# A change to a kernel

A Trainium2 kernel in raw Bass. Each change is traced through the code before it is run; then its result is given, and at the end why.

## The inputs

From the reference program:

~~~python
D_MODEL = 2048
BATCH = 1
SEQ = 256
DEPTH = 2
N_A = DEPTH // 2
N_B = DEPTH - N_A
POOL_WINDOWS = (2, 4, 8, 16)
N_POOL_GROUPS = len(POOL_WINDOWS)
POOL_GROUP = D_MODEL // N_POOL_GROUPS
N_HEADS = 16
QK_NOPE_DIM = 128
QK_ROPE_DIM = 64
QK_DIM = QK_NOPE_DIM + QK_ROPE_DIM
V_DIM = 128
Q_LORA_RANK = 512
KV_LORA_RANK = 512
ROPE_BASE = 10000.0
ATTN_SCALE = 1.0 / math.sqrt(QK_DIM)
Q_BLOCK = 128
FFN_MULT = 256
D_FF = ((8 * D_MODEL + 3 * FFN_MULT - 1) // (3 * FFN_MULT)) * FFN_MULT
NORM_EPS = 1e-6
POS_OFFSET_MAX = 4096
kernel_name = "yoco_pool_mla_hybrid"
_drawn_inputs = setup_inputs
def setup_inputs(seed: int = 0) -> dict:
    key = jax.random.key(seed)
    ks = jax.random.split(key, 24)
    f32 = jnp.float32
    def dense(k, shape, fan_in):
        return jax.random.normal(k, shape, f32) * (fan_in ** -0.5)
    def gain(k, shape):
        return 1.0 + 0.05 * jax.random.normal(k, shape, f32)
    x = jax.random.normal(ks[0], (BATCH, SEQ, D_MODEL), f32)
    positions = (jax.random.randint(ks[1], (BATCH, 1), 0, POS_OFFSET_MAX, dtype=jnp.int32)
                 + jnp.arange(SEQ, dtype=jnp.int32)[None, :])
    return {
        "x": x,
        "positions": positions,
        "pool_norm": gain(ks[2], (N_A, D_MODEL)),
        "pool_w": dense(ks[3], (N_A, N_POOL_GROUPS, POOL_GROUP, POOL_GROUP), POOL_GROUP),
        "pool_scale": gain(ks[4], (N_A, D_MODEL)),
        "kv_in_norm": gain(ks[5], (D_MODEL,)),
        "w_kv_a": dense(ks[6], (D_MODEL, KV_LORA_RANK + QK_ROPE_DIM), D_MODEL),
        "kv_latent_norm": gain(ks[7], (KV_LORA_RANK,)),
        "w_kv_b": dense(ks[8], (KV_LORA_RANK, N_HEADS * (QK_NOPE_DIM + V_DIM)), KV_LORA_RANK),
        "attn_norm": gain(ks[9], (N_B, D_MODEL)),
        "w_q_a": dense(ks[10], (N_B, D_MODEL, Q_LORA_RANK), D_MODEL),
        "q_latent_norm": gain(ks[11], (N_B, Q_LORA_RANK)),
        "w_q_b": dense(ks[12], (N_B, Q_LORA_RANK, N_HEADS * QK_DIM), Q_LORA_RANK),
        "w_o": dense(ks[13], (N_B, N_HEADS * V_DIM, D_MODEL), N_HEADS * V_DIM),
        "ffn_norm": gain(ks[14], (DEPTH, D_MODEL)),
        "w_gate": dense(ks[15], (DEPTH, D_MODEL, D_FF), D_MODEL),
        "w_up": dense(ks[16], (DEPTH, D_MODEL, D_FF), D_MODEL),
        "w_down": dense(ks[17], (DEPTH, D_FF, D_MODEL), D_FF),
        "final_norm": gain(ks[18], (D_MODEL,)),
    }
def setup_inputs(seed=0):
    import zlib
    import numpy as np
    out = dict(_drawn_inputs(seed))
    spreads = {}
    factors = {'kv_in_norm': 5.579, 'kv_latent_norm': 5.946, 'attn_norm': 8.0, 'q_latent_norm': 8.0}
    for name, (base, spread) in spreads.items():
        noise = np.random.default_rng([zlib.crc32(name.encode()), seed]).standard_normal(out[name].shape)
        drawn = base * np.exp(spread * noise) if base else spread * noise
        out[name] = __import__('jax').numpy.asarray(drawn.astype(out[name].dtype))
    for name, factor in factors.items():
        out[name] = (out[name] * factor).astype(out[name].dtype)
    return out
~~~

## The kernel

This version passes the check below. Parts that the changes do not touch are left out, as marked.

~~~python
from contextlib import ExitStack
import numpy as np
import concourse.bass as bass
from concourse import mybir
F32 = mybir.dt.float32
F32R = mybir.dt.float32r
I32 = mybir.dt.int32
ALU = mybir.AluOpType
ACT = mybir.ActivationFunctionType
P = 128
SEQ = 256
D_MODEL = 2048
D_FF = 5632
WINDOWS = (2, 4, 8, 16)
HEADS = 16
NOPE, ROPE, V_DIM = 128, 64, 128
# ... lines 17 to 19 left out
DT = D_MODEL // P
LT = LATENT // P
FH = D_FF // P // 2
GROUPS = len(WINDOWS)
GT = DT // GROUPS
PAD = max(WINDOWS)
HG = HEADS // 2
WARM_UP = 10
WEIGHT_SLOTS = 8
SPLIT_SLOTS = 4
TILES = 8
DTILES = FH // 2
COLS = 4 * P
LAST = D_MODEL // COLS
# ... lines 34 to 40 stand in the diff
C_FREQ = C_MASK + 2 * P
C_SIGN = C_FREQ + 1
C_COLS = C_SIGN + 1
SPILL = P + PAD
BAND_IN = SPILL + P
B_FIRST, B_SECOND, B_LOW, B_COLS = 0, SEQ, SEQ + P, SEQ + P + PAD
G_POOL, G_SCALE, G_KV, G_ATTN, G_FFN0, G_FFN1, G_FINAL, G_LKV, G_LQ, G_COLS = (
    0, DT, 2 * DT, 3 * DT, 4 * DT, 5 * DT, 6 * DT, 7 * DT, 7 * DT + LT, 7 * DT + 2 * LT)
def chunk_plan():
    chunks, tiles, c, t = {}, {}, 0, 0
    for name, nc_, nt in (
        ("pool", 2 * GROUPS, DT),
# ... lines 53 to 56 left out
    ):
        chunks[name], tiles[name] = c, t
        c, t = c + nc_, t + nt
    chunks["end"] = c
    return chunks, tiles
# ... lines 62 to 74 left out
def plus(n, i, per):
    return n if i is None else i * per + n
def trunk(nc, xT, positions, consts, bands, gains, pool_w, w_kv_a, w_k_pe, w_q_a, w_kv_k, w_kv_v, w_q_nope, w_q_pe,
          w_o, w_gate, w_up, w_down, w_last, final_gain, out):
    with ExitStack() as ctx:
        def sem(name):
            return ctx.enter_context(nc.semaphore(name))
# ... lines 82 to 84 left out
        raw = sb("raw", [P, WEIGHT_SLOTS, DTILES * P])
# ... lines 86 to 101 left out
        KB = 1024
# ... lines 103 to 111 left out
        x_square = at("x_square", [P, DT, SEQ], F32, pool_at)
        z = at("z", [P, 2, 2, 2, GT * P], F32R, pool_at)
        x_pool = at("x_pool", [P, DT, SEQ], F32, pool_at + 16 * KB)
        band_in = at("band_in", [P, GROUPS, BAND_IN], F32, pool_at + 32 * KB)
        band = at("band", [P, GROUPS, B_COLS], F32R, pool_at + 38 * KB)
# ... lines 117 to 134 left out
        y = at("y", [P, 2, D_MODEL], F32, region_at)
        gain_row = at("gain_row", [P, D_MODEL], F32, region_at + 16 * KB)
        last_stat = at("last_stat", [P, 2, LAST + 4], F32, region_at + 24 * KB)
        pos_i = at("pos_i", [P, SEQ], I32, scratch_at + 4 * KB + KB // 2)
        angle = at("angle", [P, SEQ], F32, scratch_at)
        turns = at("turns", [P, SEQ], F32, scratch_at + KB)
        def square_of(t):
            return (cross, sums)[t % 4 // 2][:, t % 2, :]
        def mix_bank(t):
            return t % GT if t < DT - GT else GT + t % GT
        def last_bank(q, s):
            return 4 + 2 * (q % 2) + s
# ... lines 147 to 152 stand in the diff
        hi_ready = sem("hi_ready")
        lo_ready = sem("lo_ready")
        chunks_used = sem("chunks_used")
        evacuated = sem("evacuated")
        xg_hi = sem("xg_hi")
        xg_ready = sem("xg_ready")
        cross_ready = sem("cross_ready")
# ... lines 160 to 163 left out
        act_ready = sem("act_ready")
        squares_added = sem("squares_added")
        stats_summed = sem("stats_summed")
        root_ready = sem("root_ready")
        rstd_ready = sem("rstd_ready")
        squares_ready = sem("squares_ready")
        quarter_ready = sem("quarter_ready")
        pool_gained = sem("pool_gained")
        square_made = sem("square_made")
        init_ready = sem("init_ready")
        band_landed = sem("band_landed")
        band_ready = sem("band_ready")
        z_hi = sem("z_hi")
        z_ready = sem("z_ready")
        mixed = sem("mixed")
        angle_ready = sem("angle_ready")
        table_ready = sem("table_ready")
        pos_landed = sem("pos_landed")
        lat_sum = sem("lat_sum")
        lat_scaled = sem("lat_scaled")
        lat_hi = sem("lat_hi")
# ... lines 185 to 214 left out
        y_done_v = sem("y_done_v")
        y_done_a = sem("y_done_a")
        stored = sem("stored")
# ... lines 218 to 224 left out
        @block.sync
        def _(sp):
            def load(n, src, i=None):
                before = n - WEIGHT_SLOTS
                if before >= CHUNK["up0"]:
                    sp.wait_ge(lo_ready, plus(made(before), i, BODY))
# ... lines 231 to 248 stand in the diff
            def ffn(layer, half):
                up, down = UPS[2 * layer + half], DOWNS[2 * layer + half]
                def up_body(b, i=None):
                    for c in range(BODY * b, BODY * (b + 1)):
                        of_up, part = c % 4 // 2, c % 2
                        if half == 0 and c < 4:
                            of_up, part = part, of_up
                        w = w_up if of_up else w_gate
                        row = ((layer * 2 + half) * FH + c // 4) * 2 + part
                        load(CHUNK[up] + c, w[plus(row, i, 4)], i)
                peel = 1 - half
                for b in range(peel):
                    up_body(b)
                with sp.Fori(0, FH // 2 - peel) as i:
                    up_body(peel, i)
                tiles = LAST_DT if (layer, half) == (1, 1) else DT
                with sp.Fori(0, tiles // 4) as i:
                    for c in range(BODY):
                        load(CHUNK[down] + c, w_down[plus((layer * 2 + half) * DT * 2 + c, i, BODY)], i)
            ffn(0, 0)
            ffn(0, 1)
            for c in range(2 * LT):
                load(CHUNK["qa"] + c, w_q_a[c])
            for c in range(2 * LT):
                load(CHUNK["kva"] + c, w_kv_a[c])
            for c in range(2):
                n = CHUNK["kpe"] + c
                sp.wait_ge(lo_ready, made(n - WEIGHT_SLOTS))
                sp.dma_start(raw[:, n % WEIGHT_SLOTS, 0:TILES * ROPE], w_k_pe[c]).then_inc(
                    landed[n % WEIGHT_SLOTS], 16)
            with sp.Fori(0, HG // 2) as i:
                for g in range(2):
                    for c, w in enumerate((w_q_pe, w_q_nope, w_kv_k, w_kv_v)):
                        load(CHUNK["heads"] + 4 * g + c, w[plus(g, i, 2)], i)
            with sp.Fori(0, DT // 4) as i:
                for c in range(BODY):
                    load(CHUNK["wo"] + c, w_o[plus(2 * (c % 4) + c // 4, i, BODY)], i)
            ffn(1, 0)
            ffn(1, 1)
# ... lines 288 to 298 stand in the diff
                s = n % SPLIT_SLOTS
                pe.matmul(ps[:, bank, :], w_hi[:, s, j * P:(j + 1) * P], moving, start=start, stop=False)
                return pe.matmul(ps[:, bank, 0:SEQ], w_lo[:, s, j * P:(j + 1) * P], moving[:, 0:SEQ],
                                 start=False, stop=stop)
            def product_one(n, j, bank, moving, start, stop):
                s = n % SPLIT_SLOTS
                dst = ps[:, bank, 0:SEQ]
                pe.matmul(dst, w_hi[:, s, j * P:(j + 1) * P], moving[:, 0:SEQ], start=start, stop=False)
                pe.matmul(dst, w_hi[:, s, j * P:(j + 1) * P], moving[:, SEQ:], start=False, stop=False)
                return pe.matmul(dst, w_lo[:, s, j * P:(j + 1) * P], moving[:, 0:SEQ], start=False, stop=stop)
# ... lines 309 to 311 left out
            def long_tile(n, t, operand, kts, i=None, per=0, each=None, product=product3):
                for c in range(2):
# ... lines 314 to 316 left out
                    for j in range(kts):
                        kt = c * kts + j
                        if each is not None:
# ... lines 320 to 322 left out
            def first_tiles(n, t, xg_before, chunks=range(4)):
                for c in chunks:
                    half, m = c // 2, c % 2
                    pe.wait_ge(lo_ready, made(n + c))
                    if half == 0:
# ... lines 328 to 331 left out
                    for j in range(TILES):
                        kt = half * TILES + j
# ... lines 334 to 338 left out
                pe.wait_ge(squares_added, squares_before(k + 1))
                pe.wait_ge(root_ready, k)
                pe.matmul(ps[:, STATS, 0:SEQ], ones[:, :], square_sum[:, :], start=True,
                          stop=True).then_inc(stats_summed, 1)
            pe.wait_ge(init_ready, INIT)
            for _ in range(WARM_UP):
# ... lines 345 to 363 stand in the diff
                mm.then_inc(stats_summed, 1)
            def mix(g):
                pe.wait_ge(z_ready, 2 * g + 2)
                for j in range(GT):
                    t = GT * g + j
                    if 4 <= t < 12:
                        pe.wait_ge(evacuated, t - 3)
                    bank = mix_bank(t)
                    first_hi, first_lo = (z[:, g % 2, 0, part, j * P:(j + 1) * P] for part in range(2))
                    second_hi, second_lo = (z[:, g % 2, 1, part, j * P:(j + 1) * P] for part in range(2))
                    pe.matmul(ps[:, bank, 0:SEQ], first_hi, band[:, g, B_FIRST:B_FIRST + SEQ], start=True, stop=False)
                    pe.matmul(ps[:, bank, 0:SPILL], first_lo, band[:, g, B_FIRST:B_FIRST + SPILL], start=False,
                              stop=False)
                    pe.matmul(ps[:, bank, 0:PAD], first_hi, band[:, g, B_LOW:B_LOW + PAD], start=False, stop=False)
                    pe.matmul(ps[:, bank, P:SEQ], second_hi, band[:, g, B_SECOND:B_SECOND + P], start=False,
                              stop=False)
                    pe.matmul(ps[:, bank, P:SEQ], second_lo, band[:, g, B_SECOND:B_SECOND + P], start=False,
                              stop=True).then_inc(mixed, 1)
            pool_product(0, 0)
            pool_product(0, 1)
            pool_product(1, 0)
            token_squares()
            pool_product(1, 1)
            pe.wait_ge(band_ready, 3)
# ... lines 388 to 393 stand in the diff
            mix(2)
            def ffn(layer, half, xg_before, stats):
                p = 2 * layer + half
                n0, t0 = CHUNK[UPS[p]], TILE[UPS[p]]
                peel = 0
                if half == 0:
                    peel = 1
                    if layer == 0:
                        first_tiles(n0, t0, xg_before, (0,))
                        mix(GROUPS - 1)
# ... lines 404 to 450 left out
            def value_part(g, i=None):
# ... lines 452 to 454 left out
                for m in range(2):
                    bank_free(t + m, i, 16)
                    dst = ps[:, (t + m) % 4, 0:2 * V_DIM]
                    for kt in range(LT):
# ... lines 459 to 462 left out
                        pe.matmul(dst, c_hi, wh, start=(kt == 0), stop=False)
                        pe.matmul(dst, c_hi, wl, start=False, stop=False)
                        mm = pe.matmul(dst, c_lo, wh, start=False, stop=(kt == LT - 1))
# ... lines 466 to 481 left out
            def scores(g, hh, i=None):
# ... lines 483 to 490 left out
                for qt in range(2):
                    nk = (qt + 1) * P
                    dst = ps[:, SCORES + hh, qt * P:qt * P + nk]
                    cols = slice(qt * P, (qt + 1) * P)
                    q_hi, q_lo = q_buf[:, b, hh, cols], q_buf[:, b, hh, SEQ + qt * P:SEQ + (qt + 1) * P]
                    k_hi, k_lo = k_buf[:, b, hh, 0:nk], k_buf[:, b, hh, SEQ:SEQ + nk]
                    pe.matmul(dst, q_hi, k_hi, start=True, stop=False)
                    pe.matmul(dst, q_hi, k_lo, start=False, stop=False)
                    pe.matmul(dst, q_lo, k_hi, start=False, stop=False)
                    both = qpe_buf[:, b, hh, cols]
                    pe.matmul(dst, both, kpe_hi[:, 0:nk], start=False, stop=False)
                    mm = pe.matmul(dst, both, kpe_lo[:, hh, 0:nk], start=False, stop=True)
# ... lines 503 to 509 left out
            def head_output(g, hh, i=None):
# ... lines 511 to 516 left out
                for kt in range(2):
                    v_hi = v_buf[:, b, kt, 0, hh * V_DIM:(hh + 1) * V_DIM]
                    v_lo = v_buf[:, b, kt, 1, hh * V_DIM:(hh + 1) * V_DIM]
                    cols = slice(0, 2 * P) if kt == 0 else slice(2 * P, 3 * P)
                    dst = ps[:, HEADS_OUT + hh, kt * P:SEQ]
# ... lines 522 to 525 left out
            def wo_part(c, i=None, each=None):
                n, t = CHUNK["wo"] + c, TILE["wo"] + 4 * (c // BODY) + c % 4
                half = c // 4 % 2
# ... lines 529 to 531 left out
                for j in range(TILES):
                    kt = half * TILES + j
                    if each is not None:
# ... lines 535 to 585 left out
            def residual(s):
                for j in range(COLS // P):
                    pe.matmul(ps[:, last_bank(LAST - 1, s), j * P:(j + 1) * P], x[:, LAST_DT + j, s * P:(s + 1) * P],
                              const[:, C_IDENT:C_IDENT + P], start=(j == 0), stop=False, is_transpose=True)
            def last_part(c, s):
                n = CHUNK["last"] + c
                w = n % SPLIT_SLOTS
                dst = ps[:, last_bank(LAST - 1, s), :]
                for j in range(KPC):
                    kt = KPC * c + j
                    hi, lo = (act[:, kt, part * SEQ + s * P:part * SEQ + (s + 1) * P] for part in range(2))
                    wh, wl = w_hi[:, w, j * COLS:(j + 1) * COLS], w_lo[:, w, j * COLS:(j + 1) * COLS]
                    pe.matmul(dst, hi, wh, start=False, stop=False)
                    pe.matmul(dst, hi, wl, start=False, stop=False)
                    mm = pe.matmul(dst, lo, wh, start=False, stop=(kt == FH - 1))
# ... lines 601 to 612 left out
            for c in range(both):
# ... lines 614 to 616 left out
                if c == 0:
                    pe.wait_ge(evacuated, t0 + LAST_DT)
                    turn(LAST - 2, last_bank(LAST - 2, 0))
# ... lines 620 to 626 left out
        def _(sc):
            def split(n, i=None):
# ... lines 629 to 631 left out
                src = raw[:, n % WEIGHT_SLOTS, 0:e]
                if CHUNK["kpe"] <= n < CHUNK["kpe"] + 2:
                    src = raw[:, n % WEIGHT_SLOTS, 0:TILES * ROPE].rearrange("p (k o c) -> p k o c", k=TILES, o=1)
                    src = src.broadcast_to([P, TILES, 2, ROPE])
                sc.wait_ge(landed[n % WEIGHT_SLOTS], plus(16 * (n // WEIGHT_SLOTS + 1), i, 16))
                if n >= CHUNK["up0"] + SPLIT_SLOTS:
                    sc.wait_ge(chunks_used, plus(n - SPLIT_SLOTS + 1, i, BODY))
                dst = w_hi[:, n % SPLIT_SLOTS, 0:e]
                if CHUNK["kpe"] <= n < CHUNK["kpe"] + 2:
                    dst = dst.rearrange("p (k o c) -> p k o c", k=TILES, o=2)
                nc.scalar.activation(dst, src, ACT.Copy).then_inc(hi_ready, 1)
            def root_of(k, features):
                sc.wait_ge(stats_summed, k)
                if k >= 2:
                    sc.wait_ge(rstd_ready, k - 1)
                nc.scalar.activation(root[:, :], ps[:, STATS, 0:SEQ], ACT.Sqrt, bias=eps[:, :],
                                     scale=1.0 / features).then_inc(root_ready, 1)
            def gained(t, tile_count, col, dst, i=None, per=0):
                sc.wait_ge(evacuated, plus(tile_count, i, per))
                nc.scalar.activation(dst[:, plus(t, i, per), 0:SEQ], x[:, plus(t, i, per), :], ACT.Identity,
                                     scale=gain[:, plus(col + t, i, per), :]).then_inc(xg_hi, 1)
# ... lines 653 to 666 stand in the diff
                    sc.wait_ge(mixed, GT * (g - 1))
                for s in range(2):
                    nc.scalar.activation(z[:, g % 2, s, 0, :], ps[:, 4 + 2 * (g % 2) + s, :], ACT.Identity,
                                         scale=tok_rstd[:, s, :]).then_inc(z_hi, 1)
            def group_gained(g):
                for t in range(GT * g, GT * g + GT):
                    gained(t, TILE["pool"] + t + 1, G_FFN0, xg)
            def group_squares(g):
                for t in range(GT * g, GT * g + GT):
                    if t >= 4:
                        sc.wait_ge(squares_added, t - 3)
# ... lines 678 to 688 stand in the diff
                                 scale=1.0 / D_MODEL).then_inc(root_ready, 1)
            sc.wait_ge(rstd_ready, 1)
            product_hi(0)
            pool_gain(3)
            product_hi(1)
            for g in range(GROUPS):
                group_gained(g)
# ... lines 696 to 699 left out
            def ffn_tile(p, f, splits, i=None):
# ... lines 701 to 703 left out
                nc.scalar.activation(cross[:, :, :], ps[:, bank:bank + 2, SEQ:], ACT.Copy).then_inc(cross_ready, 1)
# ... lines 705 to 709 left out
                nc.scalar.activation(act[:, plus(f, i, 2), 0:SEQ], product[:, :], ACT.Copy).then_inc(act_hi, 1)
                splits[2]()
            def ffn(layer, half, stats):
                p = 2 * layer + half
# ... lines 714 to 716 left out
                if stats is not None:
                    root_of(stats, D_MODEL)
# ... lines 719 to 731 left out
                def down(d, i=None):
                    split(n1 + 2 * d + SPLIT_SLOTS, i)
                    if half == 1 and layer == 0:
# ... lines 735 to 750 left out
            def lat_pair(name, m):
# ... lines 752 to 754 left out
                nc.scalar.activation(cross[:, :, :], ps[:, t % 4:t % 4 + 2, SEQ:], ACT.Copy).then_inc(cross_ready, 1)
            def lat_split(which, number, col):
                for t in range(LT):
                    if t % 2 == 0:
                        sc.wait_ge(lat_scaled, 2 * number + t // 2 + 1)
                    nc.scalar.activation(latent[:, which, t, 0:SEQ], lat_raw[:, t, :], ACT.Identity,
                                         scale=gain[:, col + t, :]).then_inc(lat_hi, 1)
            n0 = CHUNK["qa"]
            for w in range(3):
                split(n0 + w + SPLIT_SLOTS)
                xk_some(2)
                if w == 1:
                    root_of(3, D_MODEL)
# ... lines 768 to 786 left out
            def swap_halves(dst, src, done):
                for q in range(4):
                    nc.scalar.activation(dst[32 * q:32 * q + 32, :], src[32 * (q ^ 1):32 * (q ^ 1) + 32, :],
                                         ACT.Copy).then_inc(done, 1)
            root_of(5, LATENT)
            def key_hi():
                sc.wait_ge(key_turned, 1)
                nc.scalar.activation(kpe_hi[:, :], key_raw[:, :], ACT.Copy).then_inc(key_rope_hi, 1)
            def pair_hi(g, part, dst, i):
                n, t = CHUNK["heads"] + 4 * g + part, TILE["heads"] + 8 * g + 2 * part
                sc.wait_ge(chunks_used, plus(n + 1, i, BODY))
                nc.scalar.activation(dst[:, g % 2, :, 0:SEQ], ps[:, t % 4:t % 4 + 2, 0:SEQ],
                                     ACT.Copy).then_inc(pair_hi_ready, 1)
            def value_hi(g, i):
                n, t = CHUNK["heads"] + 4 * g + 3, TILE["heads"] + 8 * g + 6
                sc.wait_ge(chunks_used, plus(n + 1, i, BODY))
                nc.scalar.activation(v_buf[:, g % 2, :, 0, :], ps[:, t % 4:t % 4 + 2, 0:2 * V_DIM],
                                     ACT.Copy).then_inc(value_hi_ready, 1)
# ... lines 805 to 810 left out
            def rope_hi(g, i):
                sc.wait_ge(rope_done, plus(g + 1, i, 2))
                src = gate_act[:, :].rearrange("p (o t) -> p o t", o=1).broadcast_to([P, 2, SEQ])
                nc.scalar.activation(qpe_buf[:, g % 2, :, :], src, ACT.Copy).then_inc(query_rope_hi, 1)
            def probT_hi_half(g, i):
                sc.wait_ge(probT_ready, plus(2 * g + 2, i, 4))
                nc.scalar.activation(probT[:, :, 0, :], ps[:, SCORES:SCORES + 2, 0:3 * P],
                                     ACT.Copy).then_inc(probT_hi, 1)
            def heads_hi_half(g, i):
                sc.wait_ge(head_ready, plus(2 * g + 2, i, 4))
                for hh in range(2):
                    nc.scalar.activation(heads[:, plus(2 * g + hh, i, 4), 0:SEQ], ps[:, HEADS_OUT + hh, 0:SEQ],
                                         ACT.Copy).then_inc(head_hi, 1)
# ... lines 824 to 892 left out
            nc.scalar.activation(last_stat[:, 0, LAST + 3:], eps[:, :], ACT.Sqrt)
            def last_square(q, s):
                nc.scalar.activation(y[:, s, q * COLS:(q + 1) * COLS], ps[:, last_bank(q, s), :], ACT.Square,
                                     accum_out=last_stat[:, s, q:q + 1]).then_inc(last_squared, 1)
# ... lines 897 to 901 left out
            for c in range(2 * LAST_DT + LAST_CHUNKS):
# ... lines 903 to 905 left out
                if c == 2 * LAST_DT + 1:
                    turned_squares(LAST - 2)
            for s in range(2):
# ... lines 909 to 911 left out
                    sc.wait_ge(chunks_used, CHUNK["end"])
                last_square(LAST - 1, s)
                sc.wait_ge(last_squared, 2 * LAST - 1 + s)
                sc.wait_ge(last_sum, s + 1)
                nc.scalar.activation(last_stat[:, s, LAST:LAST + 1], last_stat[:, s, LAST - 1:LAST], ACT.Sqrt,
                                     bias=last_stat[:, s, LAST + 2:LAST + 3],
# ... lines 918 to 927 stand in the diff
            def step(ins):
                steps[0] += 1
                ins.then_inc(v_step, 1)
                ve.wait_ge(v_step, plus(steps[0], steps[1], steps[2]))
            def loop(count, per, body):
                with ve.Fori(0, count) as i:
# ... lines 934 to 939 left out
            def split(n, i=None):
# ... lines 941 to 943 left out
                src, hi, lo = raw[:, n % WEIGHT_SLOTS, 0:e], w_hi[:, n % SPLIT_SLOTS, 0:e], w_lo[:, n % SPLIT_SLOTS, 0:e]
                if CHUNK["kpe"] <= n < CHUNK["kpe"] + 2:
                    src = raw[:, n % WEIGHT_SLOTS, 0:TILES * ROPE].rearrange("p (k o c) -> p k o c", k=TILES, o=1)
                    src = src.broadcast_to([P, TILES, 2, ROPE])
# ... lines 948 to 950 left out
                nc.vector.tensor_tensor(lo, src, hi.bitcast(F32), ALU.subtract).then_inc(lo_ready, 1)
# ... lines 952 to 955 left out
            def gained(t, col, dst, number, i=None, per=0):
                ve.wait_ge(xg_hi, plus(number, i, per))
                nc.vector.scalar_tensor_tensor(
                    dst[:, plus(t, i, per), SEQ:], x[:, plus(t, i, per), :], gain[:, plus(col + t, i, per), :],
                    dst[:, plus(t, i, per), 0:SEQ].bitcast(F32), ALU.mult, ALU.subtract).then_inc(xg_ready, 1)
            def rope_angles():
                step(nc.vector.tensor_copy(turns[:, :], pos_i[:, :]))
                step(nc.vector.tensor_scalar(angle[:, :], turns[:, :], const[:, C_FREQ:C_FREQ + 1], None, ALU.mult))
                magic = 1.5 * 2.0 ** 23
                step(nc.vector.tensor_scalar(turns[:, :], angle[:, :], 1.0 / (2.0 * np.pi), None, ALU.mult))
                step(nc.vector.tensor_scalar(turns[:, :], turns[:, :], magic, None, ALU.add))
                step(nc.vector.tensor_scalar(turns[:, :], turns[:, :], -magic, None, ALU.add))
                rest = 2.0 * np.pi
                for part in range(5):
                    e = np.floor(np.log2(rest)) - 7
                    c = float(np.floor(rest / 2.0 ** e) * 2.0 ** e) if part < 4 else float(np.float32(rest))
                    rest -= c
                    step(nc.vector.scalar_tensor_tensor(angle[:, :], turns[:, :], -c, angle[:, :], ALU.mult, ALU.add))
                pi_low = 3.1415925
                step(nc.vector.tensor_scalar(angle[:, :], angle[:, :], pi_low, -pi_low, ALU.min, ALU.max))
# ... lines 976 to 991 stand in the diff
            ve.wait_ge(rstd_ready, 1)
            def product_lo(g):
                for s in range(2):
                    ve.wait_ge(z_hi, 2 * g + s + 1)
                    nc.vector.scalar_tensor_tensor(
                        z[:, g % 2, s, 1, :], ps[:, 4 + 2 * (g % 2) + s, :], tok_rstd[:, s, :],
                        z[:, g % 2, s, 0, :].bitcast(F32), ALU.mult, ALU.subtract).then_inc(z_ready, 1)
            def pool_out(t):
                ve.wait_ge(mixed, t + 1)
                nc.vector.scalar_tensor_tensor(x[:, t, :], ps[:, mix_bank(t), 0:SEQ], gain[:, G_SCALE + t, :],
                                               x[:, t, :], ALU.mult, ALU.add).then_inc(evacuated, 1)
            product_lo(0)
            product_lo(1)
            for g in range(GROUPS):
                for t in range(GT * g, GT * g + GT):
                    pool_out(t)
                for t in range(GT * g, GT * g + GT):
# ... lines 1009 to 1012 left out
            def ffn_tile(p, f, splits, i=None):
# ... lines 1014 to 1016 left out
                nc.vector.tensor_tensor(sums[:, :, :], ps[:, bank:bank + 2, 0:SEQ], cross[:, :, :],
                                        ALU.add).then_inc(evacuated, 2)
# ... lines 1019 to 1026 left out
                nc.vector.tensor_tensor(act[:, plus(f, i, 2), SEQ:], product[:, :],
                                        act[:, plus(f, i, 2), 0:SEQ].bitcast(F32),
                                        ALU.subtract).then_inc(act_ready, 1)
                splits[2]()
            def into_x(t, d, used, i=None, per=0):
# ... lines 1032 to 1034 left out
                step(nc.vector.tensor_tensor(xd, ps[:, b, 0:SEQ], xd, ALU.add))
                nc.vector.tensor_tensor(xd, ps[:, b, SEQ:], xd, ALU.add).then_inc(evacuated, 1)
            def ffn(layer, half, stats, xg_before):
                p = 2 * layer + half
# ... lines 1039 to 1041 left out
                if stats is not None:
# ... lines 1043 to 1057 left out
                def down(d, i=None):
                    split(n1 + 2 * d + SPLIT_SLOTS, i)
                    into_x(t1 + d, d, n1 + 2 * d + 2, i, 4)
                    if half == 1 and layer == 0:
# ... lines 1062 to 1076 left out
            def lat_add(name, m):
# ... lines 1078 to 1082 left out
                nc.vector.tensor_tensor(sums[:, :, :], ps[:, t % 4:t % 4 + 2, 0:SEQ], cross[:, :, :],
                                        ALU.add).then_inc(evacuated, 2)
# ... lines 1085 to 1092 left out
            def lat_norm(which, number, col, beside=(lambda: None, lambda: None)):
# ... lines 1094 to 1098 left out
                for t in range(LT):
                    ve.wait_ge(lat_hi, number * LT + t + 1)
                    nc.vector.scalar_tensor_tensor(
                        latent[:, which, t, SEQ:], lat_raw[:, t, :], gain[:, col + t, :],
                        latent[:, which, t, 0:SEQ].bitcast(F32), ALU.mult, ALU.subtract).then_inc(lat_ready, 1)
            ve.wait_ge(table_ready, 2)
            step(nc.vector.tensor_scalar(sin[:, :], sin[:, :], const[:, C_SIGN:C_SIGN + 1], None, ALU.mult))
# ... lines 1106 to 1135 left out
            nc.vector.tensor_tensor(lat_square[:, 0, :], lat_square[:, 0, :], lat_square[:, 1, :],
                                    ALU.add).then_inc(pair_squared, 1)
# ... lines 1138 to 1143 left out
            def key_lo():
                ve.wait_ge(key_rope_hi, 1)
                for hh in range(2):
                    rows = slice(64 * hh, 64 * hh + 64)
                    nc.vector.tensor_tensor(kpe_lo[rows, hh, :], key_raw[rows, :], kpe_hi[rows, :].bitcast(F32),
                                            ALU.subtract).then_inc(kpe_ready, 1)
            def pair_lo(g, part, dst, i):
                t = TILE["heads"] + 8 * g + 2 * part
                ve.wait_ge(pair_hi_ready, plus(2 * g + part, i, 4))
                nc.vector.tensor_tensor(dst[:, g % 2, :, SEQ:], ps[:, t % 4:t % 4 + 2, 0:SEQ],
                                        dst[:, g % 2, :, 0:SEQ].bitcast(F32), ALU.subtract).then_inc(evacuated, 2)
            def value_lo(g, i):
                t = TILE["heads"] + 8 * g + 6
                ve.wait_ge(value_hi_ready, plus(g + 1, i, 2))
                nc.vector.tensor_tensor(v_buf[:, g % 2, :, 1, :], ps[:, t % 4:t % 4 + 2, 0:2 * V_DIM],
                                        v_buf[:, g % 2, :, 0, :].bitcast(F32), ALU.subtract).then_inc(evacuated, 2)
# ... lines 1160 to 1165 left out
            def rope_lo(g, i):
# ... lines 1167 to 1170 left out
                nc.vector.tensor_tensor(qpe_buf[a, g % 2, 1, :], gate_act[b, :], qpe_buf[b, g % 2, 1, :].bitcast(F32),
                                        ALU.subtract).then_inc(qpe_ready, 1)
            def probT_lo_half(g, i):
                ve.wait_ge(probT_hi, plus(g + 1, i, 2))
                nc.vector.tensor_tensor(probT[:, :, 1, :], ps[:, SCORES:SCORES + 2, 0:3 * P],
                                        probT[:, :, 0, :].bitcast(F32), ALU.subtract).then_inc(probT_split, 1)
            def heads_lo_half(g, i):
# ... lines 1178 to 1180 left out
                nc.vector.tensor_tensor(heads[:, plus(2 * g + 1, i, 4), SEQ:], ps[:, HEADS_OUT + 1, 0:SEQ],
                                        heads[:, plus(2 * g + 1, i, 4), 0:SEQ].bitcast(F32),
                                        ALU.subtract).then_inc(head_split, 1)
            def row_max(g, hh, i):
                ve.wait_ge(scores_ready, plus(2 * g + hh + 1, i, 4))
                nc.vector.tensor_copy(stat[:, hh, 7:8], eps[:, :])
                for qt in range(2):
                    nk = (qt + 1) * P
                    mask = const[:, C_MASK + 2 * P - nk:C_MASK + 2 * P]
                    ins = nc.vector.tensor_tensor_reduce(
                        prob[:, hh, qt * P:qt * P + nk], ps[:, SCORES + hh, qt * P:qt * P + nk], mask, ATTN_SCALE,
                        -3.0e38, ALU.add, ALU.max, stat[:, hh, qt:qt + 1])
                step(ins)
                nc.vector.tensor_scalar(stat[:, hh, 2:4], stat[:, hh, 0:2], -1.0, None, ALU.mult).then_inc(max_ready, 1)
            def normalise(g, hh, i):
                ve.wait_ge(exp_ready, plus(4 * g + 2 * hh + 2, i, 8))
                step(nc.vector.reciprocal(stat[:, hh, 6:8], stat[:, hh, 4:6]))
# ... lines 1198 to 1260 left out
            def last_gain(q, s):
                ve.wait_ge(last_squared, 2 * q + s + 1)
                cols = slice(q * COLS, (q + 1) * COLS)
                nc.vector.tensor_tensor(y[:, s, cols], ps[:, last_bank(q, s), :], gain_row[:, cols],
# ... lines 1265 to 1267 left out
            for c in range(2 * LAST_DT + LAST_CHUNKS):
# ... lines 1269 to 1274 left out
                if c == 2 * LAST_DT + 1:
                    last_gain(LAST - 2, 0)
                    last_gain(LAST - 2, 1)
            for s in range(2):
                step(nc.vector.tensor_tensor(last_stat[:, s, 0:1], last_stat[:, s, 0:1], last_stat[:, s, 1:2], ALU.add))
                step(nc.vector.tensor_tensor(last_stat[:, s, 0:1], last_stat[:, s, 0:1], last_stat[:, s, 2:3], ALU.add))
                nc.vector.tensor_scalar(last_stat[:, s, LAST + 2:LAST + 3], last_stat[:, s, 0:1], 1.0 / D_MODEL, EPS,
                                        ALU.mult, ALU.add).then_inc(last_sum, 1)
            for s in range(2):
                last_gain(LAST - 1, s)
                ve.wait_ge(last_root, s + 1)
                nc.vector.reciprocal(last_stat[:, s, LAST + 1:LAST + 2],
                                     last_stat[:, s, LAST:LAST + 1]).then_inc(last_rstd, 1)
                ve.wait_ge(last_rstd, s + 1)
                ve.wait_ge(y_gained, 2 * LAST - 1 + s)
                for k in (0, 1):
                    cols = slice(Y_CUTS[k], Y_CUTS[k + 1])
                    nc.vector.tensor_scalar(y[:, s, cols], y[:, s, cols], last_stat[:, s, LAST + 1:LAST + 2], None,
                                            ALU.mult).then_inc(y_done_v, 1)
        @block.gpsimd
        def _(gp):
            steps = [0, None, 0]
            def step(ins):
                steps[0] += 1
                ins.then_inc(p_step, 1)
                gp.wait_ge(p_step, plus(steps[0], steps[1], steps[2]))
            for ap, value in ((ones[:, :], 1.0), (eps[:, :], EPS), (band[:, :, :].bitcast(F32), 0.0),
# ... lines 1302 to 1313 stand in the diff
                                        ALU.add).then_inc(squares_added, 1)
                gp.wait_ge(squares_added, plus(squares_before(k) + d + 1, i, 4))
            def start_sum(k):
                gp.wait_ge(stats_summed, k)
                step(nc.gpsimd.memset(square_sum[:, :], 0.0))
            def stream_squares(k, phase):
                start_sum(k)
                def tile(d, i=None):
                    gp.wait_ge(evacuated, plus(TILE[phase] + d + 1, i, 4))
                    add_square(k, x[:, plus(d, i, 4), :], d, i)
                start = steps[0]
                with gp.Fori(0, DT // 4 - 1) as i:
# ... lines 1326 to 1331 left out
            def latent_squares(k, number):
                start_sum(k)
                for d in range(SQUARED[k - 1]):
                    gp.wait_ge(lat_sum, 2 * number + d // 2 + 1)
                    add_square(k, lat_raw[:, d, :], d)
            def split(n):
                gp.wait_ge(hi_ready, made(n))
                e, s = chunk_elems(n), n % SPLIT_SLOTS
                nc.gpsimd.tensor_tensor(w_lo[:, s, 0:e], raw[:, n % WEIGHT_SLOTS, 0:e], w_hi[:, s, 0:e].bitcast(F32),
                                        ALU.subtract).then_inc(lo_ready, 1)
            start_sum(1)
            for t in range(DT):
                gp.wait_ge(square_made, t + 1)
                nc.gpsimd.tensor_tensor(square_sum[:, :], square_sum[:, :], square_of(t),
                                        ALU.add).then_inc(squares_added, 1)
                gp.wait_ge(squares_added, t + 1)
            stream_squares(2, "down1")
            latent_squares(3, 0)
            gp.wait_ge(chunks_used, CHUNK["kva"])
            step(nc.gpsimd.memset(kpe_lo[:, :, :].bitcast(F32), 0.0))
            latent_squares(4, 1)
            n = CHUNK["qa"] + 16 + SPLIT_SLOTS
            gp.wait_ge(lo_ready, made(n - 1))
            split(n)
            gp.wait_ge(evacuated, TILE["heads"] + 2)
            step(nc.gpsimd.tensor_tensor(cross[:, 0, :], cross[:, 0, :], sin[:, :], ALU.mult))
            nc.gpsimd.tensor_tensor(gate_act[:, :], gate_act[:, :], cross[:, 0, :], ALU.add).then_inc(rope_done, 1)
            gp.wait_ge(key_swapped, 4)
            nc.gpsimd.tensor_tensor(key_raw[:, :], key_raw[:, :], cos[:, :], ALU.mult)
            step(nc.gpsimd.tensor_tensor(product[:, :], product[:, :], sin[:, :], ALU.mult))
            nc.gpsimd.tensor_tensor(key_raw[:, :], key_raw[:, :], product[:, :], ALU.add).then_inc(key_turned, 1)
            def rotate(g, i=None):
                gp.wait_ge(evacuated, plus(TILE["heads"] + 8 * g + 2, i, 16))
                step(nc.gpsimd.tensor_tensor(cross[:, g % 2, :], cross[:, g % 2, :], sin[:, :], ALU.mult))
                nc.gpsimd.tensor_tensor(gate_act[:, :], gate_act[:, :], cross[:, g % 2, :],
                                        ALU.add).then_inc(rope_done, 1)
            rotate(1)
            start = steps[0]
            with gp.Fori(0, HG // 2 - 1) as i:
# ... lines 1371 to 1375 left out
def shape_constants():
# ... lines 1377 to 1380 left out
    half = ROPE // 2
    freq = np.float32(10000.0) ** (-np.arange(half, dtype=np.float32) / np.float32(half))
    c[:, C_FREQ] = np.tile(freq, P // half)
    c[:, C_SIGN] = np.tile(np.repeat([-1.0, 1.0], half), P // ROPE)
    return c
def pool_bands():
    s, t = np.arange(P)[:, None], np.arange(SPILL)[None, :]
    out = np.zeros((P, GROUPS, BAND_IN), np.float32)
    for g, w in enumerate(WINDOWS):
        seen, own = (t >= s) & (t < s + w), (t == s).astype(np.float32)
        out[:, g, 0:SPILL] = np.where(seen, 1.0 / np.minimum(t + 1.0, w), 0.0) - own
        out[:, g, SPILL:] = (np.where(seen, 1.0 / w, 0.0) - own)[:, 0:P]
# ... lines 1393 to 1397 left out
def kernel(**inputs):
# ... lines 1399 to 1406 left out
    down = a["w_down"].reshape(4 * FH * P, D_MODEL)
    arrays = {
        "xT": a["x"][0].T.reshape(DT, P, SEQ).transpose(1, 0, 2),
        "positions": a["positions"].reshape(SEQ),
        "consts": shape_constants(),
        "bands": pool_bands(),
# ... lines 1413 to 1415 left out
        "pool_w": a["pool_w"][0].reshape(2 * GROUPS, 2, P, GT * P).transpose(0, 2, 1, 3).reshape(2 * GROUPS, P, -1),
# ... lines 1417 to 1429 left out
        "final_gain": a["final_norm"].reshape(D_MODEL),
# ... lines 1431 to 1439 left out
~~~

## The check

Each version is built for the chip and then run in the instruction-level simulator with its race detector on. The run must end, and the outputs must be finite and agree with the reference within bounds. A version can fail by a data race, a semaphore race, a deadlock, NaN or inf, wrong values, a read of memory that it has not written, or a refusal by the build. The simulator fills memory that was never written with NaN and refuses most reads of bytes that still belong to an earlier tile. The race detector takes semaphore waits and drains, with what follows from them, as order. Queue order serves between TensorE's matmuls and transposes, except in the row-tile case below; on another engine it does not order a compute instruction's write after an earlier compute instruction's read, whatever the distance. It also counts as data races, when nothing orders them, two engines on one PSUM bank and 32-partition quadrant, reads included; two matmuls from different row tiles of one tiling mode into one bank and quadrant; and two Pool instructions in which different Q7 cores both read or both write the same 16 partitions, the cores being counted from each operand's start partition. A wait on an engine's compute instruction covers its earlier compute instructions. Most reads of SBUF or PSUM bytes last written under another tensor's name are refused, padding included.

## Change 1, to the kernel above

~~~diff
--- before.py
+++ after.py
@@ -34,7 +34,7 @@
 LAST_DT = DT - COLS // P
 KPC = 2
 LAST_CHUNKS = FH // KPC
-Y_CUTS = (0, D_MODEL * 5 // 16, D_MODEL * 5 // 8, D_MODEL * 13 // 16, D_MODEL)
+Y_CUTS = (0, D_MODEL * 11 // 32, D_MODEL * 11 // 16, D_MODEL)
 BODY = WEIGHT_SLOTS
 C_IDENT = 0
 C_MASK = C_IDENT + P
@@ -147,6 +147,8 @@
         ps = ctx.enter_context(nc.psum_tensor("ps", [P, 8, 512], F32))
         SCORES, HEADS_OUT, STATS = 4, 6, 7
         x_landed = [sem(f"x_landed{q}") for q in range(4)]
+        x_half = [sem(f"x_half{q}") for q in (0, 3)]
+        w_first = sem("w_first")
         const_landed = sem("const_landed")
         gain_landed = sem("gain_landed")
         landed = [sem(f"landed{s}") for s in range(WEIGHT_SLOTS)]
@@ -231,18 +233,26 @@
                 elif before >= 0:
                     sp.wait_ge(chunks_used, before + 1)
                 sp.dma_start(raw[:, n % WEIGHT_SLOTS, 0:chunk_elems(n)], src).then_inc(landed[n % WEIGHT_SLOTS], 16)
-            def load_x(q):
-                sp.dma_start(x[:, 4 * q:4 * q + 4, :], xT[:, 4 * q:4 * q + 4, :]).then_inc(x_landed[q], 16)
-            load_x(0)
+            def load_x(q, tiles=slice(0, GT), done=None):
+                part = slice(GT * q + tiles.start, GT * q + tiles.stop)
+                sp.dma_start(x[:, part, :], xT[:, part, :]).then_inc(x_landed[q] if done is None else done, 16)
+            def load_bands(groups):
+                sp.dma_start(band_in[:, groups, :], bands[:, groups, :]).then_inc(band_landed, 16)
             sp.dma_start(gain[:, :, :], gains).then_inc(gain_landed, 16)
-            load(0, pool_w[0])
+            load_x(0, slice(0, 2), x_half[0])
+            sp.dma_start(raw[:, 0, 0:GT * P], pool_w[0][:, 0:GT * P]).then_inc(w_first, 16)
+            load_x(0, slice(2, GT))
+            sp.dma_start(raw[:, 0, GT * P:2 * GT * P], pool_w[0][:, GT * P:]).then_inc(landed[0], 16)
+            load(1, pool_w[1])
             load_x(1)
+            load(2, pool_w[2])
             load_x(2)
-            load(1, pool_w[1])
-            load_x(3)
-            load(2, pool_w[2])
-            sp.dma_start(band_in[:, :, :], bands).then_inc(band_landed, 16)
-            for c in range(3, 2 * GROUPS):
+            load_bands(slice(0, 1))
+            load_x(3, slice(0, 2), x_half[1])
+            load_x(3, slice(2, GT))
+            load(3, pool_w[3])
+            load_bands(slice(1, GROUPS))
+            for c in range(4, 2 * GROUPS):
                 load(c, pool_w[c])
             sp.dma_start(const[:, :], consts).then_inc(const_landed, 16)
             sp.dma_start(pos_i[:, :], positions.partition_broadcast(P)).then_inc(pos_landed, 16)
@@ -288,11 +298,11 @@
             for c in range(LAST_CHUNKS):
                 load(CHUNK["last"] + c, w_last[c])
             for half in range(2):
-                for done, k in ((y_done_v, 0), (y_done_a, 2), (y_done_v, 1), (y_done_a, 3)):
-                    sp.wait_ge(done, 2 * half + k % 2 + 1)
+                for k in range(2):
+                    sp.wait_ge(y_done_v, 2 * half + k + 1)
                     cols = slice(Y_CUTS[k], Y_CUTS[k + 1])
                     sp.dma_start(out[half, :, cols], y[:, half, cols]).then_inc(stored, 16)
-            sp.wait_ge(stored, 2 * 4 * 16)
+            sp.wait_ge(stored, 2 * 3 * 16)
         @block.tensor
         def _(pe):
             def product3(n, j, bank, moving, start, stop):
@@ -345,19 +355,18 @@
                 pe.matmul(ps[:, SCORES, 0:P], ones[:, :], ones[:, :], start=True, stop=True)
             def pool_product(g, half):
                 c = 2 * g + half
-                pe.wait_ge(landed[c], 16)
-                for s in range(2):
-                    if half == 0 and g >= 2:
-                        pe.wait_ge(z_ready, 2 * (g - 2) + s + 1)
-                    for j in range(2):
-                        kt = 2 * half + j
-                        if s == 0:
-                            pe.wait_ge(pool_gained, GT * g + kt + 1)
+                for j in range(2):
+                    kt = 2 * half + j
+                    pe.wait_ge(w_first if (c, j) == (0, 0) else landed[c], 16)
+                    pe.wait_ge(pool_gained, GT * g + kt + 1)
+                    for s in range(2):
+                        if kt == 0 and g >= 2:
+                            pe.wait_ge(z_ready, 2 * (g - 2) + s + 1)
                         mm = pe.matmul(ps[:, 4 + 2 * (g % 2) + s, :], x_pool[:, GT * g + kt, s * P:(s + 1) * P],
                                        raw[:, c, j * GT * P:(j + 1) * GT * P], start=(kt == 0), stop=(kt == GT - 1))
                 mm.then_inc(chunks_used, 1)
             def token_squares():
-                pe.wait_ge(quarter_ready, 4)
+                pe.wait_ge(quarter_ready, 5)
                 for s in range(2):
                     mm = pe.matmul(ps[:, s, 0:2], x_square[:, DT - GT, s * P:(s + 1) * P], ones[:, 0:2],
                                    start=True, stop=True)
@@ -388,6 +397,7 @@
             mix(0)
             pool_product(2, 0)
             pool_product(2, 1)
+            pe.wait_ge(band_ready, 6)
             mix(1)
             pool_product(3, 0)
             pool_product(3, 1)
@@ -653,14 +663,13 @@
             sc.wait_ge(init_ready, INIT)
             nc.scalar.activation(stat[:, 0, 7:8], eps[:, :], ACT.Sqrt)
             def pool_gain(q):
-                sc.wait_ge(x_landed[q], 16)
                 for t in range(GT * q, GT * q + GT):
+                    sc.wait_ge(x_half[0] if t < 2 else x_landed[q], 16)
                     nc.scalar.activation(x_pool[:, t, :], x[:, t, :], ACT.Identity,
                                          scale=gain[:, G_POOL + t, :]).then_inc(pool_gained, 1)
-            def quarter_square(q):
-                sc.wait_ge(x_landed[q], 16)
-                nc.scalar.activation(x_square[:, 4 * q:4 * q + 4, :], x[:, 4 * q:4 * q + 4, :],
-                                     ACT.Square).then_inc(squares_ready, 1)
+            def squares_of(done, tiles):
+                sc.wait_ge(done, 16)
+                nc.scalar.activation(x_square[:, tiles, :], x[:, tiles, :], ACT.Square).then_inc(squares_ready, 1)
             def product_hi(g):
                 sc.wait_ge(chunks_used, 2 * g + 2)
                 if g >= 2:
@@ -678,11 +687,12 @@
                     nc.scalar.activation(square_of(t), x[:, t, :], ACT.Square).then_inc(square_made, 1)
             sc.wait_ge(gain_landed, 16)
             pool_gain(0)
-            quarter_square(0)
+            squares_of(x_landed[0], slice(0, 4))
             pool_gain(1)
-            quarter_square(1)
-            quarter_square(2)
-            quarter_square(3)
+            squares_of(x_landed[1], slice(4, 8))
+            squares_of(x_landed[2], slice(8, 12))
+            squares_of(x_half[1], slice(12, 14))
+            squares_of(x_landed[3], slice(14, 16))
             pool_gain(2)
             sc.wait_ge(stats_summed, 1)
             nc.scalar.activation(tok_root[:, :, :], ps[:, 0:2, 0:1], ACT.Sqrt, bias=eps[:, :],
@@ -918,10 +928,11 @@
                                      scale=1.0 / D_MODEL).then_inc(last_root, 1)
                 sc.wait_ge(last_rstd, s + 1)
                 sc.wait_ge(y_gained, 2 * LAST - 1 + s)
-                for k in (2, 3):
-                    cols = slice(Y_CUTS[k], Y_CUTS[k + 1])
-                    nc.scalar.activation(y[:, s, cols], y[:, s, cols], ACT.Copy,
-                                         scale=last_stat[:, s, LAST + 1:LAST + 2]).then_inc(y_done_a, 1)
+                cols = slice(Y_CUTS[2], Y_CUTS[3])
+                nc.scalar.activation(y[:, s, cols], y[:, s, cols], ACT.Copy,
+                                     scale=last_stat[:, s, LAST + 1:LAST + 2]).then_inc(y_done_a, 1)
+                sc.wait_ge(y_done_a, s + 1)
+                nc.scalar.dma_start(out[s, :, cols], y[:, s, cols]).then_inc(stored, 16)
         @block.vector
         def _(ve):
             steps = [0, None, 0]
@@ -976,16 +987,24 @@
                 step(nc.vector.scalar_tensor_tensor(turns[:, :], angle[:, :], -1.0, angle[:, :], ALU.mult, ALU.max))
                 nc.vector.tensor_scalar(turns[:, :], turns[:, :], -1.0, float(np.pi / 2), ALU.mult,
                                         ALU.add).then_inc(angle_ready, 1)
-            for q in range(4):
+            def added(dst, src):
+                return nc.vector.tensor_tensor(x_square[:, dst, :], x_square[:, dst, :], x_square[:, src, :], ALU.add)
+            for q in range(3):
                 ve.wait_ge(squares_ready, q + 1)
-                a, b, c = x_square[:, 4 * q:4 * q + 2, :], x_square[:, 4 * q + 2:4 * q + 4, :], x_square[:, 4 * q, :]
-                step(nc.vector.tensor_tensor(a, a, b, ALU.add))
-                ins = nc.vector.tensor_tensor(c, c, x_square[:, 4 * q + 1, :], ALU.add)
+                t = GT * q
+                step(added(slice(t, t + 2), slice(t + 2, t + 4)))
+                ins = added(t, t + 1)
                 if q >= 1:
                     step(ins)
-                    ins = nc.vector.tensor_tensor(c, c, x_square[:, 4 * q - 4, :], ALU.add)
+                    ins = added(t, t - GT)
                 ins.then_inc(quarter_ready, 1)
                 ve.wait_ge(quarter_ready, q + 1)
+            for h in range(2):
+                ve.wait_ge(squares_ready, 4 + h)
+                t = DT - GT + 2 * h
+                step(added(t, t + 1))
+                (added(t, t - GT) if h == 0 else added(t - 2, t)).then_inc(quarter_ready, 1)
+                ve.wait_ge(quarter_ready, 4 + h)
             ve.wait_ge(gain_landed, 16)
             ve.wait_ge(root_ready, 1)
             nc.vector.reciprocal(tok_rstd[:, :, :], tok_root[:, :, :]).then_inc(rstd_ready, 1)
@@ -1302,12 +1321,16 @@
                               (stat[:, :, :], 0.0)):
                 nc.gpsimd.memset(ap, value).then_inc(init_ready, 1)
             gp.wait_ge(init_ready, INIT)
-            gp.wait_ge(band_landed, 16)
-            nc.gpsimd.tensor_copy(band[:, :, B_FIRST:B_FIRST + SPILL], band_in[:, :, 0:SPILL]).then_inc(band_ready, 1)
-            nc.gpsimd.tensor_copy(band[:, :, B_SECOND:B_SECOND + P], band_in[:, :, SPILL:]).then_inc(band_ready, 1)
-            gp.wait_ge(band_ready, 2)
-            nc.gpsimd.tensor_tensor(band[:, :, B_LOW:B_LOW + PAD], band_in[:, :, 0:PAD],
-                                    band[:, :, B_FIRST:B_FIRST + PAD].bitcast(F32), ALU.subtract).then_inc(band_ready, 1)
+            for k, groups in enumerate((slice(0, 1), slice(1, GROUPS))):
+                gp.wait_ge(band_landed, 16 * (k + 1))
+                nc.gpsimd.tensor_copy(band[:, groups, B_FIRST:B_FIRST + SPILL],
+                                      band_in[:, groups, 0:SPILL]).then_inc(band_ready, 1)
+                nc.gpsimd.tensor_copy(band[:, groups, B_SECOND:B_SECOND + P],
+                                      band_in[:, groups, SPILL:]).then_inc(band_ready, 1)
+                gp.wait_ge(band_ready, 3 * k + 2)
+                nc.gpsimd.tensor_tensor(band[:, groups, B_LOW:B_LOW + PAD], band_in[:, groups, 0:PAD],
+                                        band[:, groups, B_FIRST:B_FIRST + PAD].bitcast(F32),
+                                        ALU.subtract).then_inc(band_ready, 1)
             def add_square(k, src, d, i=None):
                 step(nc.gpsimd.tensor_tensor(square[:, :], src, src, ALU.mult))
                 nc.gpsimd.tensor_tensor(square_sum[:, :], square_sum[:, :], square[:, :],
~~~

### Trace

1. Hunks in order.
- `Y_CUTS` becomes (0, 704, 1408, 2048), three pieces instead of four.
- New semaphores: `x_half` (two) and `w_first`.
- Sync loads: x quarters 0 and 3 are each cut in two, pool chunk 0 is cut in two, and `bands` is cut into group 0 and groups 1 to 3, both on `band_landed`.
- Sync stores: two per half on `y_done_v`; the `stored` total is 96.
- TensorE `pool_product`: the j loop is now outside the s loop, with waits on `w_first` or `landed[c]`; `token_squares` waits for `quarter_ready` 5.
- TensorE: a wait for `band_ready` 6 before `mix(1)`.
- ScalarE: `pool_gain` waits per tile; `squares_of` runs five times.
- ScalarE tail: one multiply and one DMA per half.
- VectorE: the x_square tree has three quarters and two halves.
- GpSimd: the band build runs twice.

2. x loads. `load_x(0, slice(0, 2), x_half[0])` writes tiles 0 and 1, and `load_x(0, slice(2, GT))` writes tiles 2 and 3 on `x_landed[0]`. Can a reader see a half that has not landed? `pool_gain(0)` waits for `x_half[0]` at t = 0 and 1, and for `x_landed[0]` at t = 2 and 3. `squares_of(x_landed[0], slice(0, 4))` follows on ScalarE, so both waits have been taken. For quarter 3, `squares_of(x_half[1], slice(12, 14))` and `squares_of(x_landed[3], slice(14, 16))` wait for one half each. `pool_gain(3)` comes later on the same engine and is covered by both. Each of these semaphores has exactly one DMA, so 16 means that DMA is complete.

3. Chunk 0. `raw[:, 0, 0:512]` lands on `w_first` and columns 512 to 1023 on `landed[0]`. TensorE at (c, j) = (0, 0) waits for `w_first`; at (0, 1) it waits for `landed[0]`. For c = 1 to 7 both trips wait for `landed[c]` at 16. `landed[0]` still gains one 16 for chunk 0, so the later count `16 * (n // WEIGHT_SLOTS + 1)` = 32 for n = 8 is unchanged. The reload of slot 0 waits for `chunks_used` 1, which the last matmul of `pool_product(0, 0)` raises after both halves were waited for.

4. Matmul order. For g = 0, half 0 the order is now j0s0, j0s1, j1s0, j1s1, into banks 4 and 5. Could a `start` clear another open group? The two groups are in different banks, and the Trainium skill's PSUM page limits the clear to the bank holding the output. `start` is at kt = 0 and `stop` at kt = 3, once per bank. For g = 2 the waits are `z_ready` 1 for s = 0 and 2 for s = 1, both at kt = 0, before banks 4 and 5 are overwritten. Their producer `product_lo(0)` needs chunks 0 and 1 only, so no cycle forms there. `chunks_used` rises once per chunk, as before.

5. Squares tree. For q = 0: tiles 0:2 += 2:4, then 0 += 1. For q = 1: 4:6 += 6:8, 4 += 5, 4 += 0. For q = 2 tile 8 holds the sum of 0 to 11. For h = 0, `squares_ready` 4: 12 += 13, then 12 += 8. For h = 1, `squares_ready` 5: 14 += 15, then 12 += 14. Tile 12 then holds all sixteen, and `token_squares` reads `DT - GT` = 12 after `quarter_ready` 5. Each dependent add is separated by `step` or by `ve.wait_ge(quarter_ready, ...)`. ScalarE makes exactly five `squares_ready` increments in that order. The values agree.

6. Does `z`, which shares the bytes of `x_square`, get written early? `product_hi(0)` stands after ScalarE's wait for `rstd_ready` 1, which follows `tok_root`, `stats_summed` 1 and the matmuls of `token_squares`. Those came after `quarter_ready` 5. No new exposure.

7. Tail. VectorE writes columns 0:704 and 704:1408; ScalarE writes 1408:2048; together they cover 2048. Sync takes `y_done_v` 1, 2, 3, 4. ScalarE waits for `y_done_a` s + 1 before its own DMA, so its write has completed. A DMA issued from ACT is legal. Six stores of 16 make 96, and `sp.wait_ge(stored, 2 * 3 * 16)` needs all of them, so no partial mix can satisfy it.

8. Band pieces in TensorE. `mix(0)` reads group 0 after `band_ready` 3; `mix(1)` and later mixes follow `band_ready` 6. GpSimd's second trip waits for `3 * 1 + 2` = 5 before its subtraction, and its six increments come from one engine. The counts are consistent, and the slices [P, 1, 272] and [P, 3, 272] are matched on both sides. `mix(1)`'s added wait depends on loads and GpSimd alone, so it cannot close a cycle.

9. Now `band_landed`. Sync issues `load_bands(slice(0, 1))`, then two x loads, `load(3, pool_w[3])`, then `load_bands(slice(1, GROUPS))`. Does anything hold the second band DMA until the first is complete? For n = 3, `before` is -5, so neither branch of `load` waits; `load_x` and `load_bands` contain no wait. Sync therefore issues both band DMAs with the first possibly unfinished, and both do `.then_inc(band_landed, 16)`.

10. GpSimd's first trip is `gp.wait_ge(band_landed, 16 * (k + 1))` with k = 0, that is 16. Can increments other than the first DMA's reach it? The Trainium skill's DMA page says a DMA's 16 is made of separate increments from engines that finish independently, that completion is not FIFO per issuing engine, and that two DMAs in flight on one semaphore can let the lower wait pass before the first has landed. For example 15 from group 0 and 1 from groups 1 to 3 make 16, while some partitions of `band_in[:, 0, :]` are still missing.

11. Could GpSimd's own progress order them? The wait for 32 comes only after the first trip's work, and Sync waits on nothing from GpSimd here, so the second DMA's issue is independent of the first wait. The x loads and `load(3)` between them give distance only, not completion. The wait for 32 is sound, since it needs both totals; the wait for 16 is the ambiguous one. The copy from `band_in[:, 0:1, 0:SPILL]` depends on it, so the data exposure is a consequence of the semaphore ambiguity.

12. Weighing. The split loads, tree, matmul order and stores close at their printed lines. The standing fault is `band_landed`: two unordered DMA increments and a wait at the intermediate value 16. It exists on every issue order that Sync takes and is met early, at GpSimd's first band copy. The forecast is a semaphore race, with a data race on `band_in` as the second naming; a pass would need same-queue DMAs to count as complete in order, which the DMA page denies.

Verdict before the run: it fails with a semaphore race (chance of passing: 13 in 100).

### Result

The version failed with a semaphore race.

~~~text
SemaphoreRace: Pool (I-9382) waits for semaphore $138 band_landed >= 16, which can be met by SP (I-92) (incremented it to 16) and also by SP (I-96) (incremented it to 32): on hardware the wait may pass after either.
~~~

## Trying a fix

Steps 9 and 10 already found this fault: SP's I-92 and I-96 are the two `load_bands` DMAs, and Pool's I-9382 waits for `band_landed` >= 16, which either can meet. A repair can give each band DMA its own semaphore, keeping both loads split.

~~~diff
--- before.py
+++ after.py
@@ -174,5 +174,5 @@
         square_made = sem("square_made")
         init_ready = sem("init_ready")
-        band_landed = sem("band_landed")
+        band_landed = [sem(f"band_landed{k}") for k in range(2)]
         band_ready = sem("band_ready")
         z_hi = sem("z_hi")
@@ -237,6 +237,6 @@
                 part = slice(GT * q + tiles.start, GT * q + tiles.stop)
                 sp.dma_start(x[:, part, :], xT[:, part, :]).then_inc(x_landed[q] if done is None else done, 16)
-            def load_bands(groups):
-                sp.dma_start(band_in[:, groups, :], bands[:, groups, :]).then_inc(band_landed, 16)
+            def load_bands(k, groups):
+                sp.dma_start(band_in[:, groups, :], bands[:, groups, :]).then_inc(band_landed[k], 16)
             sp.dma_start(gain[:, :, :], gains).then_inc(gain_landed, 16)
             load_x(0, slice(0, 2), x_half[0])
@@ -248,9 +248,9 @@
             load(2, pool_w[2])
             load_x(2)
-            load_bands(slice(0, 1))
+            load_bands(0, slice(0, 1))
             load_x(3, slice(0, 2), x_half[1])
             load_x(3, slice(2, GT))
             load(3, pool_w[3])
-            load_bands(slice(1, GROUPS))
+            load_bands(1, slice(1, GROUPS))
             for c in range(4, 2 * GROUPS):
                 load(c, pool_w[c])
@@ -1323,5 +1323,5 @@
             gp.wait_ge(init_ready, INIT)
             for k, groups in enumerate((slice(0, 1), slice(1, GROUPS))):
-                gp.wait_ge(band_landed, 16 * (k + 1))
+                gp.wait_ge(band_landed[k], 16)
                 nc.gpsimd.tensor_copy(band[:, groups, B_FIRST:B_FIRST + SPILL],
                                       band_in[:, groups, 0:SPILL]).then_inc(band_ready, 1)
~~~

Each band semaphore now has one DMA and one wait for its full 16, so neither wait can be met by the other load. GpSimd still handles group 0 first, and the `band_ready` counts of 3 and 6 stay. One more semaphore is taken. The other split loads have separate semaphores, and `stored` is awaited only at its total. The remaining risk is a later fault hidden by this early stop. Chance of passing: 92 in 100.

The patched version passed the check.

The run confirms that one semaphore per band DMA removes the reported race, and it shows no further fault; the patched version was not run on a chip. The patch cures the fault. Both band loads stay split and may still be in flight together, so no overlap or part of the change is given up, at the price of one more semaphore. The printed lines show no other place to mend.

## Why change 1 failed

The deciding rule is on the Trainium skill's DMA page: with two DMAs in flight on one semaphore, of the waits on that semaphore only one for their full total proves that either has landed. Before the change a single DMA loaded `bands`, so 16 could mean only that one.

By that page a chip could be harmed: the copy of group 0 may take stale `band_in` bytes, and the second trip never rewrites group 0.

The trace in hindsight. The forecast was right. Steps 9 to 11 decided it: no wait between the two band DMAs, one shared semaphore, and a wait at the intermediate 16.

Step 4 has a false detail: "needs chunks 0 and 1 only". `product_lo(0)` also stands behind `ve.wait_ge(rstd_ready, 1)`, which needs `token_squares` and so all of x. `token_squares()` precedes `pool_product(2, 0)` on TensorE, so the finding of no cycle there still holds.

The pass of the patched version bears out, in the simulator, that the split loads, the squares tree, the matmul order and the stores hold together; no run tested one of them alone.

To carry over. When one DMA is split into several on the same semaphore, check every wait below the full total: unless something holds the later DMA until that wait has passed or the earlier DMA has completed, its increments can meet the wait. Then give each piece its own semaphore, or raise the wait to the full total.
